# A change to a kernel

A Trainium2 kernel in raw Bass. Each change is traced through the code before it is run; then its result is given, and at the end why.

## The inputs

From the reference program:

~~~python
D_MODEL = 1024
BATCH = 1
SEQ = 256
DEPTH = 2
MIX_WIDTH = D_MODEL
SSD_HEADS = 8
SSD_HEAD_DIM = 64
SSD_INNER = SSD_HEADS * SSD_HEAD_DIM
SSD_GROUPS = 2
SSD_STATE = 128
SSD_CONV = 4
SSD_CHUNK = 256
SSD_XBC = SSD_INNER + 2 * SSD_GROUPS * SSD_STATE
SC_HEADS = 4
SC_HEAD_DIM = 64
SC_WIDTH = SC_HEADS * SC_HEAD_DIM
SC_CONV = 3
NSA_HEADS = 4
NSA_HEAD_DIM = 64
NSA_WIDTH = NSA_HEADS * NSA_HEAD_DIM
NSA_KV = NSA_HEAD_DIM
CMP_BLOCK = 32
CMP_STRIDE = 16
CMP_HIDDEN = 128
SEL_BLOCK = 64
SEL_TOPK = 16
SEL_LOCAL = 2
WINDOW = 512
Q_BLOCK = 128
ROPE_THETA = 10000.0
D_FF = 2752
FFN_CONV = 3
EPS = 1e-6
NEG = -1e30
FORCE = 1e9
IN_SIZES = (SSD_INNER, SSD_XBC, SSD_HEADS, SC_WIDTH, SC_WIDTH, SC_WIDTH, NSA_WIDTH,
            NSA_KV, NSA_KV, NSA_KV, NSA_KV, NSA_KV, NSA_KV, 3 * NSA_HEADS)
N_IN = sum(IN_SIZES)
GRID_W = 64
CTX_LEN = 256
N_MIXERS = 4
N_MOD = 9
D_FF_2 = 2816
ROPE_BASE = 10000.0
ROPE_DIM = 64
NEG_INF = -1e30
MLA_HEADS = 8
MLA_Q_RANK = 512
MLA_NOPE = 128
def setup_inputs(seed=0):
    out = dict(first_inputs(seed))
    for name, value in second_inputs(seed + 1).items():
        if name != "x":
            out[name + "_2"] = value
    return out
def setup_inputs(seed=0):
    import zlib
    import numpy as np
    out = dict(_drawn_inputs(seed))
    spreads = {}
    factors = {'ssd_d': 5.875,
     'ssd_norm_w': 3.509,
     'cmp_k_pos': 8.0,
     'cmp_v_pos': 8.0,
     'ffn_norm_w': 3.17,
     'ffn_conv_b': 3.16,
     'final_norm_w': 2.776,
     'mod_b_2': 2.872,
     'norm_g_2': 8.0,
     'final_norm_g_2': 2.802,
     'mla_q_norm_2': 8.0,
     'mla_kv_norm_2': 8.0,
     'swa_sink_2': 8.0}
    for name, (base, spread) in spreads.items():
        noise = np.random.default_rng([zlib.crc32(name.encode()), seed]).standard_normal(out[name].shape)
        drawn = base * np.exp(spread * noise) if base else spread * noise
        out[name] = jnp.asarray(drawn.astype(out[name].dtype))
    for name, factor in factors.items():
        out[name] = (out[name] * factor).astype(out[name].dtype)
    return out
~~~

## The kernel

This version passes the check below. Parts that the changes do not touch are left out, as marked.

~~~python
from contextlib import ExitStack
import concourse.bass as bass
import numpy as np
from concourse import mybir
F32 = mybir.dt.float32
F32R = mybir.dt.float32r
ALU = mybir.AluOpType
ACT = mybir.ActivationFunctionType
AXX = mybir.AxisListType.X
P = 128
DM = 1024
KD = DM // P
T = 256
EPS = 1e-6
NEG = -1e30
LAYERS = 2
HEADS, HDIM, GROUPS, STATE = 8, 64, 2, 128
# ... lines 18 to 23 left out
TM = HEADS + 64 + 64 + 12
U_KCVC, U_VCKC, U_KS, U_KW, U_Q, U_SCB, U_SCC, U_SCH, U_XBC, U_Z, U_TILES = 0, 1, 2, 3, 4, 6, 8, 10, 12, 20, 24
PAD = 3
UW = PAD + T
# ... lines 28 to 30 left out
RAW = 4
HALVES = 2
PANEL = 2048
# ... lines 34 to 50 left out
IN_ORDER = (0, 1, 3, 7, 8, 9, 10, 11, 12, 5, 6, 4)
IN_PANELS = len(IN_ORDER)
# ... lines 53 to 58 left out
SPLIT_AT = {}
# ... lines 60 to 65 left out
        SPLIT_AT[_at] = len(SPLIT_AT)
# ... lines 67 to 86 left out
FRONT = tuple(k * TM + T - TM for k in range(2, KD + 1, 2))
FRONT = tuple(zip((0,) + FRONT[:-1], FRONT))
FRONT_HALVES = ((0, FRONT[1][1]), (FRONT[1][1], FRONT[3][1]))
# ... lines 90 to 101 left out
def whole_norm(tiles, a=0, b=T):
# ... lines 103 to 107 left out
    out, at = {}, 0
# ... lines 109 to 112 left out
PARAMS, PARAM_W = table(
# ... lines 114 to 124 left out
        self.at = {}
    def take(self, name, n):
        base = self.at.get(name, 0)
        self.at[name] = base + n
        return base
# ... lines 130 to 152 left out
    at = KD * P if (name, n) == raws_of(name, 1)[-1] and name.endswith("_in") else 0
# ... lines 154 to 163 left out
def half_slot(name, n):
    return SPLIT_AT[name, n] % HALVES
def two_blocks(nc, xT, ctxT, params_d, consts_d, weights, out_d):
    ctx = ExitStack()
    with ctx:
        bytes_at = [nc.sbuf_base + 31 & ~31]
        def sb(name, shape, dt=F32, at=None):
            off = bytes_at[0] if at is None else at
            size = 4 * int(np.prod(shape[1:])) + 31 & ~31
            if at is None:
                bytes_at[0] += size
            assert off + size <= nc.sbuf_usable_end, name
            return nc.alloc_sbuf_tensor_at("sb_" + name, shape, dt, offset=off)
        sems = {}
        def S(name):
            if name not in sems:
                sems[name] = ctx.enter_context(nc.semaphore(name))
            return sems[name]
        raw = [sb(f"raw{s}", [P, PANEL]) for s in range(RAW)]
        w_hi = [sb(f"w_hi{s}", [P, PANEL], F32R) for s in range(HALVES)]
        w_lo = [sb(f"w_lo{s}", [P, PANEL], F32R) for s in range(HALVES)]
        res = sb("res", [P, KD, 2 * T])
        H = bytes_at[0]
        bytes_at[0] += 32768
        h_wide = [sb(f"h_{n}", [P, KD, 2 * T], F32R, at=H + 16384 * i) for i, n in enumerate(("hi", "lo"))]
        h_thin = [sb(f"hx_{n}", [P, KD, T], F32R, at=H + 8192 * i) for i, n in enumerate(("hi", "lo"))]
# ... lines 190 to 195 stand in the diff
        kvv = sb("kvv", [P, T], at=H + 28672)
        sct = sb("sct", [P, 2, T], at=H + 26624)
        M = bytes_at[0]
# ... lines 199 to 202 left out
        normed_f = sb("normed", [P, KD, 2 * T], at=M)
        first_squares = sb("first_squares", [P, KD, T], at=M + 16384)
        params = sb("params", [P, PARAM_W])
# ... lines 206 to 208 left out
        sq = sb("sq", [P, 2, 2 * T])
        sq_sum = sb("sq_sum", [P, 2 * T])
        eps = sb("eps", [P, 1])
        eps_squared = sb("eps_squared", [P, 1])
        first_gain = sb("first_gain", [P, KD])
# ... lines 214 to 219 stand in the diff
        sbS = sb("sbS", [P, 2, 512], at=A)
# ... lines 221 to 231 left out
        products = sb("products", [P, DM], at=A + 6144)
# ... lines 233 to 249 left out
        bank = [ctx.enter_context(nc.psum_tensor(f"bank{b}", [P, 512], F32)) for b in range(8)]
        def par(name, a=0, b=None):
            at, w = PARAMS[name]
            return params[:, at + a:at + (w if b is None else b)]
        def con(name, a=0, b=None):
            at, w = CONSTS[name]
            return consts[:, at + a:at + (w if b is None else b)]
# ... lines 257 to 261 left out
        U, at = region(0, U_TILES, UW)
        xc, at = region(at, 8, T)
        xdt, at = region(at, 2, INNER)
        yss = U[:, 0:4, PAD:UW]
        nsa_y = U[:, 4:6, PAD:UW]
        krq, at = region(at, 4, T)
        tm, at = region(at, 2, TM)
        acsT, at = region(at, T)
        nPCT, at = region(at, 2, P)
        lat_hi = sb("lat_hi", [P, 6, 512], F32R, at=M)
        lat_lo = [sb(f"lat_lo{i}", [P, 3, 512], F32R, at=H + 16384 * i + 10240) for i in range(2)]
        key_rope, at = region(6 * 512, 512)
# ... lines 274 to 284 left out
        sq_q, at = region(KD * 2 * T, 8, T)
        sq_qrot, at = region(at, 8, T)
        sq_k, at = region(at, SWA_KV, 512)
        sq_v, at = region(at, 4, T)
# ... lines 289 to 297 left out
        def h_of(N):
            return h_wide if N > T else h_thin
# ... lines 300 to 305 left out
        def mod(l, c, k, s):
            q = (l * N_MOD + c) * KD + k
            return modT[:, q, s:s + 1]
# ... lines 309 to 318 left out
        rstd_spread = bank[7][:, T:2 * T]
# ... lines 320 to 322 left out
        def in_bank(j):
            return bank[(j + 1) % 2 if j < 9 else 0]
# ... lines 325 to 332 left out
        def streams(n):
            return [(s, s * T) for s in range(n // T)]
        block = ctx.enter_context(nc.Block())
        @block.sync
        def _(sp):
            for q in (0, 2):
# ... lines 339 to 347 stand in the diff
                sp.wait_ge(S("raw_free"), k + 1)
                slot = raw_slot(name, n)
# ... lines 350 to 356 stand in the diff
            sp.wait_ge(S("stored"), 16 * (KD // 2))
# ... lines 358 to 374 left out
        def _(pe):
            tally = Tally()
            take = tally.take
            def mm(out, lhsT, rhs, start, stop):
                return nc.tensor.matmul(out, lhsT, rhs, start=start, stop=stop, skip_group_check=True)
            def mm3(out, w, x, start, stop):
                (wh, wl), (xh, xl) = w, x
                mm(out, wh, xh, start, False)
                mm(out, wh, xl, False, False)
                return mm(out, wl, xh, False, stop)
# ... lines 385 to 388 left out
            def panel(name, n):
                pe.wait_ge(S("raw_free"), RAW_AT[raws_of(name, n)[-1]] + 1 + RAW)
                slot = half_slot(name, n)
                return w_hi[slot], w_lo[slot]
# ... lines 393 to 405 left out
            def both(pair, *index):
                return tuple(x[index] for x in pair)
            def cols(w, a, n=P):
                return both(w, slice(None), slice(a, a + n))
# ... lines 410 to 422 left out
            def keep_clock(n):
                for _ in range(n):
                    mm(bank[1][:, 0:P], inv[512][:, :], inv[256][:, :], True, True)
            def sum_tokens(squares, start, stop):
                for b in range(2):
                    last = mm(token_sum(b), squares[:, b * P:(b + 1) * P], inv[1024][:, 0:4], start and b == 0, stop)
                return last
            def spread_rstd(i):
                pe.wait_ge(S("rstd_ready"), i + 1)
# ... lines 432 to 437 stand in the diff
                c = take("rms_done", 1)
                pe.wait_ge(S("rms_done"), c)
                pe.wait_ge(S("norm_sq"), b + KD - 1)
                pe.wait_ge(S("sq_added"), a + KD - 2)
# ... lines 442 to 474 left out
                def ready(k=K - 1):
                    pe.wait_ge(S("norm_split"), b + (k + 1) * per)
# ... lines 477 to 479 left out
                def ready(s, k=KD - 1):
                    pe.wait_ge(S("norm_split"), b + order.index(s) * KD + k + 1)
# ... lines 482 to 653 left out
            def mixers(l):
# ... lines 655 to 694 stand in the diff
                    o = in_bank(1)[:, t * T:(t + 1) * T]
# ... lines 696 to 699 left out
                    if t == 0:
                        panel(L + "_in", IN_ORDER[1])
# ... lines 702 to 716 stand in the diff
                            last.then_inc(S("panels_used"), 1)
                in_steps(32, 56)
                pe.wait_ge(S("consts_in"), 16)
                pe.wait_ge(S("in_evac"), e + 3)
# ... lines 721 to 895 left out
                last.then_inc(S("norm_sum"), 1)
                flips(3)
                pe.wait_ge(S("head_rstd_ready"), l + 1)
                for b in range(2):
                    last = mm(head_rstd[:, b * P:(b + 1) * P], rstd[:, b:b + 1].to_broadcast([P, P]), ident, True, True)
# ... lines 901 to 907 stand in the diff
                pe.wait_ge(S("nsa_out"), n0 + 4)
                for n in (2, 3):
                    ws[n] = panel(L + "_out", n)
                    if n == 3:
# ... lines 912 to 938 stand in the diff
# ... lines 939 to 1184 left out
        def _(act):
            take = Tally().take
            def run(out, in_, func, **kw):
                return nc.scalar.activation(out, in_, func, **kw)
            def panel_done(name, n):
                act.wait_ge(S("panels_used"), SPLIT_AT[name, n] + 1)
# ... lines 1191 to 1206 left out
                    def ahead():
                        if n < begun:
                            pass
                        elif n + 2 < count:
                            high(name, n + 2)
                        elif after and (n == count - 2 or not defer):
                            high(after, n + 2 - count)
# ... lines 1214 to 1222 left out
            def root_by_token(n):
                act.wait_ge(S("norm_sum"), n)
                sums = bank[7][:, 0:8].rearrange("p (b c) -> p b c", b=2)[:, :, 0]
                run(rstd[:, 0:2], sums, ACT.Sqrt, bias=eps[:, :]).then_inc(S("rms_done"), 1)
# ... lines 1227 to 1238 left out
            def second_high(i):
# ... lines 1240 to 1247 left out
                else:
                    if half == 0:
                        act.wait_ge(S(f"landed{raw_slot('l1_in', 2)}"), landed_value("l1_in", 2))
                    ks = slice(half * KD // 2, (half + 1) * KD // 2)
                    last = run(split_part("l1_in", 2, w_hi[s])[:, :, ks, :],
                               landed_part("l1_in", 2, raw[raw_slot("l1_in", 2)])[:, :, ks, :], ACT.Copy)
                    if half:
                        last.then_inc(S("high"), 1)
            def res_square(N, layers=False):
                run(root_warm[:, :], eps[:, :], ACT.Sqrt)
                b = take("res_done", KD)
# ... lines 1259 to 1273 stand in the diff
                a = take("sq_added", KD - 3)
                c = take("norm_sum", 2)
# ... lines 1276 to 1291 left out
            def enter(after, tools, shift, first=True, x_done=None, c_half=None):
# ... lines 1293 to 1324 left out
                for n in range(KD, 2 * KD):
# ... lines 1326 to 1367 stand in the diff
                def body(n, ahead):
# ... lines 1369 to 1509 left out
            def mixers(l):
                L = f"l{l}"
# ... lines 1512 to 1536 stand in the diff
                def silu_xbc(t):
                    act.wait_ge(S("xbc_conv"), x + t + 1)
                    run(xc[:, t, :], xc[:, t, :], ACT.Silu).then_inc(S("xbc_ready"), 1)
                def condition(i):
                    if l == 0:
                        rows = cond[:, :, :].rearrange("p s (q k) -> p s q k", k=KD)
                        act.wait_ge(S("cond_spread"), i + 1)
                        for j in range(4):
                            k, s = divmod(4 * i + j, 2)
# ... lines 1546 to 1553 stand in the diff
                        run(gate[:, :, :], tm[:, :, 136:148], ACT.Exp, scale=-1.0).then_inc(S("dt_exp"), 1)
                        run(ea[:, :], par(f"a_log{l}"), ACT.Exp).then_inc(S("dt_exp"), 1)
                act.wait_ge(S("raw_free"), RAW_AT[L + "_cmp", 1] + 1 + RAW)
                run(hid_parts[:, :], bank[6][:, 0:P], ACT.Copy).then_inc(S("hid_copied"), 1)
# ... lines 1558 to 1560 left out
# ... lines 1561 to 1573 stand in the diff
                evacuate(8)
# ... lines 1575 to 1577 left out
                def ssd_gap(t):
# ... lines 1579 to 1581 left out
                    for h2 in range(2):
                        hh, p, src = 2 * t + h2, decays[t % 2], bank[2 + 2 * (t % 2) + h2]
# ... lines 1584 to 1632 left out
# ... lines 1633 to 1639 stand in the diff
# ... lines 1640 to 1648 left out
# ... lines 1649 to 1655 stand in the diff
                copies(3)
                for i in range(2):
                    act.wait_ge(S("sc_ready"), 2 * l + i + 1)
                    run(h_thin[0][:, 4 + i, :], sct[:, i, :], ACT.Copy).then_inc(S("mix_high"), 1)
                high_y = take("ssd_scaled", 4)
                for k in range(4):
                    act.wait_ge(S("ssd_scaled"), high_y + k + 1)
                    run(h_thin[0][:, k, :], yss[:, k, :], ACT.Copy).then_inc(S("ssd_high"), 1)
                out(3)
# ... lines 1665 to 1680 stand in the diff
            ffn2_wide("m0a", "mla_down", (0, 3))
# ... lines 1682 to 1830 left out
        def _(dve):
# ... lines 1832 to 1834 left out
            def panel_done(name, n):
                dve.wait_ge(S("panels_used"), SPLIT_AT[name, n] + 1)
# ... lines 1837 to 1843 left out
            def front_low(name, i):
                if i == 0 and name == "l0_in":
                    dve.wait_ge(S("front_high"), 2)
                else:
                    dve.wait_ge(S("high"), SPLIT_AT[name, 0] + 1)
                if i:
                    dve.wait_ge(S("raw_free"), RAW_AT[name, 0] + RAW)
                s, at = half_slot(name, 0), slice(*FRONT_HALVES[i])
                V.tensor_tensor(w_lo[s][:, at], raw[raw_slot(name, 0)][:, at], w_hi[s][:, at].bitcast(F32),
                                ALU.subtract).then_inc(S("raw_free" if i else "front_low"), 1)
# ... lines 1854 to 1889 left out
                    def ahead():
                        if n + 2 < count:
                            low(name, n + 2)
                        elif after == "l1_in":
                            front_low(after, n + 2 - count)
                        elif after and (n == count - 2 or not defer):
                            low(after, n + 2 - count)
                        if n < count - 1 or not defer:
                            chunks(name, n)
# ... lines 1899 to 1906 left out
            def rms(K, N):
                c = take("rms_done", 1)
                dve.wait_ge(S("rms_done"), c + 1)
                link(V.reciprocal(rstd[:, 0:N], rstd[:, 0:N]))
            def rms_by_token(i):
                c = take("rms_done", 1)
# ... lines 1913 to 1931 stand in the diff
                    ins = V.tensor_tensor(lo, f, hi.bitcast(F32), ALU.subtract)
                else:
                    ins = V.scalar_tensor_tensor(lo, f, shift, hi.bitcast(F32), ALU.add, ALU.subtract)
                ins.then_inc(S("norm_split"), 1)
# ... lines 1936 to 2021 left out
            def down(name, N, after, gate_of=None, last=True):
                per = 2 * T // N
                def body(n, ahead):
                    if n % per == per - 1:
                        m = n // per
                        panel_done(name, n)
                        if pair_tile_of(name, m):
                            low_half = bank[4 + m % 2][:, T:2 * T]
                            link(V.scalar_tensor_tensor(res[:, m, 0:T], low_half, mod(*gate_of, m, 0), res[:, m, 0:T],
# ... lines 2031 to 2036 stand in the diff
# ... lines 2037 to 2177 left out
                def raw_low(k):
                    dve.wait_ge(S("norm_high"), b + k + 1)
                    hi, lo = (x[:, 0:T] for x in raw_of(k, gate_of))
                    V.scalar_tensor_tensor(lo, res[:, k, 0:T], gain(k), hi.bitcast(F32), ALU.mult,
                                           ALU.subtract).then_inc(S("norm_split"), 1)
# ... lines 2183 to 2243 left out
            def rope(out, x, rot, cos, sin, n, sem, work):
# ... lines 2245 to 2249 left out
                link(V.tensor_tensor(x2, x, c, ALU.mult))
# ... lines 2251 to 2263 stand in the diff
                if l:
# ... lines 2265 to 2272 left out
                def dt_biased():
                    dve.wait_ge(S("in_evac"), e + 1)
                    b2 = par(f"dt_bias{l}").unsqueeze(1).to_broadcast([P, 2, HEADS])
                    link(V.tensor_tensor(x.rearrange("p (b h) -> p b h", b=2), tm[:, :, 0:HEADS], b2, ALU.add))
                    V.scalar_tensor_tensor(dtw[:, 0, :], x, -1.0, x, ALU.mult, ALU.max).then_inc(S("dt_raw"), 1)
                def dt_soft():
# ... lines 2279 to 2293 left out
                    link(V.tensor_scalar(gate[:, :, :], gate[:, :, :], 1.0, None, ALU.add))
# ... lines 2295 to 2302 stand in the diff
                    link(V.tensor_tensor(xs, x, cos, ALU.mult))
                    return rs, xs
                def queries():
                    rs, xs = turned(U[:, U_Q:U_Q + 2, PAD:UW], 3)
# ... lines 2307 to 2312 stand in the diff
                        parts = ident.rearrange("p (c j n) -> p c j n", c=2, j=2)
                        V.memset(kc[:, :, :], 0.0)
                        V.tensor_tensor(pick[:, :, :], parts[:, :, 0, 0:N_CMP], parts[:, :, 1, 0:N_CMP], ALU.add)
# ... lines 2316 to 2323 stand in the diff
                    for c, kv in enumerate((kvr, kvv)):
# ... lines 2325 to 2339 left out
                def short_conv(t):
# ... lines 2341 to 2360 stand in the diff
                    mod_part("l1_in", IN_ORDER[1], 0)
# ... lines 2362 to 2370 stand in the diff
                conv(3)
# ... lines 2372 to 2376 left out
# ... lines 2377 to 2387 stand in the diff
                    V.tensor_copy(kc[rows, h2, :], bank[6][rows, 160:160 + N_CMP])
# ... lines 2389 to 2399 stand in the diff
                keep = con("cmp_keep").rearrange("p (b t) -> p b t", b=2)
# ... lines 2401 to 2474 left out
                out(1)
# ... lines 2476 to 2481 stand in the diff
                maxes(2)
# ... lines 2483 to 2485 left out
                maxes(3)
# ... lines 2487 to 2492 stand in the diff
                dve.wait_ge(S("rms_done"), roots + 1)
                V.reciprocal(rstd[:, 0:2], rstd[:, 0:2]).then_inc(S("head_rstd_ready"), 1)
# ... lines 2495 to 2503 left out
                for k in range(4):
                    dve.wait_ge(S("ssd_high"), y2 + k + 1)
                    V.tensor_tensor(h_thin[1][:, k, :], yss[:, k, :], h_thin[0][:, k, :].bitcast(F32),
                                    ALU.subtract).then_inc(S("mixed"), 1)
# ... lines 2508 to 2520 stand in the diff
            ffn2_wide("m0a", 0, 2, "mla_down", (0, 3))
# ... lines 2522 to 2679 left out
def tiles_of(w):
    K, M = w.shape
# ... lines 2682 to 2701 left out
        at, w = CONSTS[name]
# ... lines 2703 to 2718 left out
        put("cos" + name, np.tile(np.cos(ang), (4, 1)))
# ... lines 2720 to 2734 left out
    par = np.zeros((P, PARAM_W), np.float32)
    def put(name, v):
        at, w = PARAMS[name]
# ... lines 2738 to 2748 left out
        z, xbc, dt, scb, scc, sch, q, kc, vc, ks, vs, kw, vw, g = np.split(wi, cuts[:-1], axis=1)
# ... lines 2750 to 2819 left out
    for name, count, width, _ in STREAM:
# ... lines 2821 to 2829 left out
~~~

## The check

Each version is built for the chip and then run in the instruction-level simulator with its race detector on. The run must end, and the outputs must be finite and agree with the reference within bounds. A version can fail by a data race, a semaphore race, a deadlock, NaN or inf, wrong values, a read of memory that it has not written, or a refusal by the build. The simulator fills memory that was never written with NaN and refuses most reads of bytes that still belong to an earlier tile.

## Change 1, to the kernel above

~~~diff
--- before.py
+++ after.py
@@ -190,6 +190,7 @@
         raw_in = [sb(f"raw_{n}", [P, KD - 1, RAW_W], F32R, at=H + 16384 + 7232 * i) for i, n in enumerate(("hi", "lo"))]
         ropet = sb("ropet", [P, 2, 2 * T], at=H + 16384)
         cbT = sb("cbT", [P, GROUPS, 384], at=H + 20480)
+        turns = sb("turns", [P, 2, T], at=H + 20480)
         tpos = sb("tpos", [P, CMP_BLOCK * N_CMP + 20], at=H + 23552)
         tpos_of = tpos[:, 0:CMP_BLOCK * N_CMP].rearrange("p (c i n) -> p c i n", c=2, i=CMP_BLOCK // 2)
         kvr = sb("kvr", [P, T], at=H + 25600)
@@ -214,6 +215,7 @@
         root_warm = sb("root_warm", [P, 1])
         gate_shift = sb("gate_shift", [P, 2])
         rstd = sb("rstd", [P, 2 * T])
+        rstd_of, rstd_squared = rstd[:, T:2 * T], sq_sum[:, T:2 * T]
         inv = {n: sb(f"inv{n}", [P, P]) for n in (1024, 512, 256)}
         A = bytes_at[0]
         bytes_at[0] += 12288
@@ -339,9 +341,9 @@
                 sp.dma_start(res[:, 2 * q:2 * q + 2, 0:T], xT[:, 2 * q:2 * q + 2, :]).then_inc(S(f"x_in{q}"), 16)
             sp.sem_inc(S("raw_free"), RAW)
             for k, (name, n, width) in enumerate(ORDER):
-                if (name, n) == ("l0_in", 1):
+                if (name, n) == ("l0_in", IN_ORDER[3]):
                     sp.dma_start(params[:, KD:PARAM_W], params_d[:, KD:PARAM_W]).then_inc(S("params_in"), 16)
-                if (name, n) == ("l0_in", IN_ORDER[2]):
+                if (name, n) == ("l0_in", IN_ORDER[4]):
                     sp.dma_start(consts[:, P:CONST_W], consts_d[:, P:CONST_W]).then_inc(S("consts_in"), 16)
                 if (name, n) == ("l0_out", 0):
                     sp.dma_start(res[:, :, T:2 * T], ctxT).then_inc(S("ctx_in"), 16)
@@ -350,7 +352,10 @@
                 src = weights[name][n]
                 if name == "mod":
                     src = weights[name][n * P:(n + 1) * P].rearrange("q p k -> q (p k)")
-                sp.dma_start(raw[slot][:, 0:width], src[:, 0:width]).then_inc(S(f"landed{slot}"), 16)
+                begin = FRONT_HALVES[0][1] if k == 0 else 0
+                if begin:
+                    sp.dma_start(raw[slot][:, 0:begin], src[:, 0:begin]).then_inc(S("front_landed"), 16)
+                sp.dma_start(raw[slot][:, begin:width], src[:, begin:width]).then_inc(S(f"landed{slot}"), 16)
             for i in range(KD // 2):
                 sp.wait_ge(S("final_out"), 2 * i + 2)
                 sp.dma_start(out_d[:, 2 * i:2 * i + 2, :], normed_f[:, 2 * i:2 * i + 2, 0:T]).then_inc(S("stored"), 16)
@@ -432,6 +437,23 @@
                 for b in range(2):
                     last = mm(rstd_spread[:, b * P:(b + 1) * P], rstd[:, b:b + 1].to_broadcast([P, P]), ident, True, True)
                 last.then_inc(S("rstd_spread"), 1)
+            def first_sums():
+                for p in range(3):
+                    pe.wait_ge(S("first_added"), p + 1)
+                    sum_tokens(first_squares[:, 2 * p, :], p == 0, False)
+                pe.wait_ge(S("first_sq"), KD)
+                sum_tokens(first_squares[:, KD - 2, :], False, False)
+                sum_tokens(first_squares[:, KD - 1, :], False, True).then_inc(S("norm_sum"), 1)
+                take("rms_done", 1)
+            def token_sums():
+                b = take("norm_sq", KD)
+                a = take("sq_added", KD - 2)
+                c = take("rms_done", 1)
+                pe.wait_ge(S("rms_done"), c)
+                pe.wait_ge(S("sq_added"), a + KD - 2)
+                pe.wait_ge(S("norm_sq"), b + KD)
+                sum_tokens(sq_sum, True, False)
+                sum_tokens(sq[:, 1, :], False, True).then_inc(S("norm_sum"), 1)
             def norm_by_token(i, busy):
                 b = take("norm_sq", KD)
                 a = take("sq_added", KD - 2)
@@ -655,40 +677,34 @@
                 L = f"l{l}"
                 ready = split_input(T)
                 h = h_thin
-                e = take("in_evac", IN_PANELS)
-                scaled = KD * l
-                keep_clock(1 if l else 2)
-                for n, products in ((1, 2), (2, 2 if l else 1), (3, 1)):
-                    pe.wait_ge(S("norm_scaled"), scaled + n)
-                    keep_clock(products)
+                e = take("in_evac", 10)
+                q = take("in_scaled", 8)
+                front_high, front_low = w_hi[half_slot(L + "_in", 0)], w_lo[half_slot(L + "_in", 0)]
+                if l:
+                    pe.wait_ge(S("high"), SPLIT_AT[L + "_in", 0] + 1)
+                for k in range(KD):
+                    if l == 0 and k < KD - 2:
+                        pe.wait_ge(S("front_high"), k // 2 + 1)
+                    elif l == 0:
+                        pe.wait_ge(S("high"), 1)
+                    ready(k)
+                    for tb in range(2):
+                        o, x = bank[2 + tb][:, 0:T], both(h, slice(None), k, slice(tb * P, (tb + 1) * P))
+                        mm(o, x[0], front_high[:, k * TM:k * TM + T], k == 0, False)
+                        mm(o, x[1], front_high[:, k * TM:k * TM + T], False, False)
+                for k in range(KD):
+                    if l == 0 and k == 0:
+                        pe.wait_ge(S("front_low"), 1)
+                    if k == (0 if l else KD // 2):
+                        panel(L + "_in", 0)
+                    for tb in range(2):
+                        last = mm(bank[2 + tb][:, 0:T], h[0][:, k, tb * P:(tb + 1) * P],
+                                  front_low[:, k * TM:k * TM + T], False, k == KD - 1)
+                last.then_inc(S("panels_used"), 1)
                 if l == 0:
-                    front_high, front_low = w_hi[half_slot(L + "_in", 0)], w_lo[half_slot(L + "_in", 0)]
-                    for k in range(KD):
-                        if k < KD - 2:
-                            pe.wait_ge(S("front_high"), k // 2 + 1)
-                        else:
-                            pe.wait_ge(S("high"), 1)
-                        ready(k)
-                        for tb in range(2):
-                            o, x = bank[2 + tb][:, 0:T], both(h, slice(None), k, slice(tb * P, (tb + 1) * P))
-                            mm(o, x[0], front_high[:, k * TM:k * TM + T], k == 0, False)
-                            mm(o, x[1], front_high[:, k * TM:k * TM + T], False, False)
-                    for k in range(KD):
-                        if k == 0:
-                            pe.wait_ge(S("front_low"), 1)
-                        if k == KD // 2:
-                            panel(L + "_in", 0)
-                        for tb in range(2):
-                            last = mm(bank[2 + tb][:, 0:T], h[0][:, k, tb * P:(tb + 1) * P],
-                                      front_low[:, k * TM:k * TM + T], False, k == KD - 1)
+                    first_sums()
                 else:
-                    w = panel(L + "_in", 0)
-                    for k in range(KD):
-                        ready(k)
-                        for tb in range(2):
-                            last = mm3(bank[2 + tb][:, 0:T], both(h, slice(None), k, slice(tb * P, (tb + 1) * P)),
-                                       cols(w, k * TM, T), k == 0, k == KD - 1)
-                last.then_inc(S("panels_used"), 1)
+                    token_sums()
                 slot = half_slot(L + "_in", IN_ORDER[1])
                 pe.wait_ge(S("high"), SPLIT_AT[L + "_in", IN_ORDER[1]] + 1)
                 for t in range(2):
@@ -702,15 +718,24 @@
                     for k in range(KD):
                         at = (t * KD + k) * P
                         last = mm(o, w_lo[slot][:, at:at + P], h[0][:, k, :], False, k == KD - 1)
+                    if t == 0:
+                        if l == 0:
+                            pe.wait_ge(S("ident_in"), 16)
+                        spread_rstd(l)
                 last.then_inc(S("panels_used"), 1)
                 held = {}
+                def taken(i):
+                    if 3 <= i < 10 or i == 11:
+                        pe.wait_ge(S("in_scaled"), q + (i - 2 if i < 10 else 8))
+                    else:
+                        pe.wait_ge(S("in_evac"), e + min(i, 9) + 1)
                 def in_steps(a, b):
                     for i in range(a, b):
                         j, t, k = i // 16, i // 8 % 2, i % 8
                         if t == k == 0:
                             held[0] = panel(L + "_in", IN_ORDER[j])
                             if j >= 3:
-                                pe.wait_ge(S("in_evac"), e + (j if j > 9 else j - 1))
+                                taken(j - 1 if j > 9 else j - 2)
                         last = mm3(in_bank(j)[:, t * T:(t + 1) * T], cols(held[0], (t * KD + k) * P),
                                    both(h, slice(None), k), k == 0, k == KD - 1)
                         if t and k == KD - 1:
@@ -901,7 +926,7 @@
                 last.then_inc(S("head_rstd_spread"), 1)
                 product(3)
                 ws[0] = panel(L + "_out", 0)
-                pe.wait_ge(S("in_evac"), e + IN_PANELS)
+                taken(11)
                 out_part(0, MIXED)
                 ws[1] = panel(L + "_out", 1)
                 out_part(1, MIXED)
@@ -912,27 +937,13 @@
                         pe.wait_ge(S("res_done"), r + 2)
                     out_part(n, MIXED)
             pe.wait_ge(S("fills"), 5)
-            keep_clock(10)
-            for p in range(3):
-                pe.wait_ge(S("first_added"), p + 1)
-                sum_tokens(first_squares[:, 2 * p, :], p == 0, False)
-                keep_clock(2 if p < 2 else 1)
-            pe.wait_ge(S("first_sq"), KD - 1)
-            sum_tokens(first_squares[:, KD - 2, :], False, False)
-            pe.wait_ge(S("first_sq"), KD)
-            sum_tokens(first_squares[:, KD - 1, :], False, True).then_inc(S("norm_sum"), 1)
-            take("rms_done", 1)
-            keep_clock(2)
-            pe.wait_ge(S("ident_in"), 16)
-            spread_rstd(0)
+            keep_clock(14)
             for l in range(LAYERS):
                 mixers(l)
                 ffn1_raw(l)
                 if l == LAYERS - 1:
                     norm(KD, T, 1024, at=T)
                 down(f"l{l}_down", T, take("ff_mid", FF1_TILES))
-                if l < LAYERS - 1:
-                    norm_by_token(l + 1, 1)
             sums = ffn2_wide("m0a", first_norm(), order=(1, 0), sums_at=2)
             h = h_wide
             first_panels("mla_down", (0, 1), stream_input((0, 1)), sums)
@@ -1259,15 +1270,18 @@
                 c = take("norm_sum", 0)
                 one, _ = square_apart(KD, lambda k: res[:, k, 0:N], N, 7)
                 def tile(k):
+                    if layers and k == KD - 1:
+                        second_high(0)
                     act.wait_ge(S("res_done"), b + k + 1)
+                    if layers:
+                        run(h_thin[0][:, k, :], res[:, k, 0:T], ACT.Identity,
+                            scale=par("attn_norm1", k, k + 1)).then_inc(S("norm_high"), 1)
                     one(k)
-                    if k == KD - 1:
-                        if layers:
-                            second_high(0)
+                    if k == KD - 1 and layers:
+                        for i in range(1, 4):
+                            second_high(i)
+                    elif k == KD - 1:
                         root_by_token(c + 1)
-                        if layers:
-                            second_high(1)
-                            second_high(2)
                 return tile
             def square_by_stream():
                 run(root_warm[:, :], eps[:, :], ACT.Sqrt)
@@ -1326,42 +1340,15 @@
                     if n == KD and c_half:
                         c_half()
                     tile(n)
-            def high_input(N, shift=None, K=KD, between=None):
-                b = take("norm_scaled", K * (N // T))
-                h = h_of(N)[0]
-                n = 0
-                for k in range(K):
-                    for s, at in streams(N):
-                        n += 1
-                        act.wait_ge(S("norm_scaled"), b + n)
-                        if shift:
-                            last = run(h[:, k, at:at + T], normed_f[:, k, at:at + T], ACT.Identity,
-                                       bias=mod(*shift, k, s))
-                        else:
-                            last = run(h[:, k, at:at + T], normed_f[:, k, at:at + T], ACT.Copy)
-                        last.then_inc(S("norm_high"), 1)
-                        if between and n == 3:
-                            between()
             def first_input():
-                b = take("norm_scaled", KD)
                 slot, s = raw_slot("l0_in", 0), half_slot("l0_in", 0)
-                def front(i):
+                for i in range(4):
                     if i == 0:
+                        act.wait_ge(S("front_landed"), 16)
+                    if i == 2:
                         act.wait_ge(S(f"landed{slot}"), landed_value("l0_in", 0))
                     at = slice(*FRONT[i])
                     run(w_hi[s][:, at], raw[slot][:, at], ACT.Copy).then_inc(S("front_high" if i < 3 else "high"), 1)
-                def tiles(*ks):
-                    for k in ks:
-                        act.wait_ge(S("norm_scaled"), b + k + 1)
-                        run(h_thin[0][:, k, :], normed_f[:, k, 0:T], ACT.Copy).then_inc(S("norm_high"), 1)
-                front(0)
-                tiles(0)
-                front(1)
-                tiles(1, 2)
-                front(2)
-                tiles(3, 4)
-                front(3)
-                tiles(5, 6, 7)
             def down(name, N, after=None, last=True, begun=0):
                 per = 2 * T // N
                 tile = res_square(N, after == "l1_in") if last else take("res_done", KD)
@@ -1512,25 +1499,34 @@
                 if l == 0:
                     first_input()
                     high("l0_in", 1)
-                else:
-                    high_input(T, between=lambda: second_high(3))
-                e = take("in_evac", IN_PANELS)
+                    take("norm_sum", 1)
+                root_by_token(take("norm_sum", 0))
+                q = take("in_scaled", 8)
+                e = take("in_evac", 10)
                 x = take("xbc_conv", 8)
                 def evacuate(j):
                     n = IN_ORDER[j]
-                    panel_done(L + "_in", n)
                     src = in_bank(j)[:, :].rearrange("p (a t) -> p a t", a=2)
+                    u = U[:, 2 * n - 2:2 * n, PAD:UW]
+                    if 3 <= j < 9:
+                        act.wait_ge(S("in_scaled"), q + j - 2)
+                    else:
+                        panel_done(L + "_in", n)
                     if j == 0:
+                        act.wait_ge(S("rstd_ready"), l + 1)
                         for tb in range(2):
-                            last = run(tm[:, tb, :], bank[2 + tb][:, 0:TM], ACT.Copy)
+                            last = run(tm[:, tb, :], bank[2 + tb][:, 0:TM], ACT.Identity, scale=rstd[:, tb:tb + 1])
                     elif j == 1:
                         last = run(U[:, U_KCVC:U_KS + 1:2, PAD:UW], src, ACT.Copy)
+                    elif j in (7, 8):
+                        last = run(u, u, ACT.Silu)
+                    elif j in (2, 10):
+                        last = run(u, src, ACT.Copy)
                     else:
-                        last = run(U[:, 2 * n - 2:2 * n, PAD:UW], src, ACT.Silu if j in (7, 8) else ACT.Copy)
-                    for t in range(2) if 3 <= j < 7 else ():
-                        q = 2 * (j - 3) + t
-                        last = run(xc[:, q, :], src[:, t, :], ACT.Identity, scale=par(f"conv_w{l}", 4 * q + 3, 4 * q + 4),
-                                   bias=par(f"conv_b{l}", q, q + 1))
+                        for t in range(2):
+                            p = 2 * (j - 3) + t
+                            last = run(xc[:, p, :], u[:, t, :], ACT.Identity, scale=par(f"conv_w{l}", 4 * p + 3, 4 * p + 4),
+                                       bias=par(f"conv_b{l}", p, p + 1))
                     last.then_inc(S("in_evac"), 1)
                 def ahead(j):
                     high(*((L + "_in", IN_ORDER[j + 2]) if j + 2 < IN_PANELS else (L + "_out", j + 2 - IN_PANELS)))
@@ -1546,8 +1542,12 @@
                             last = run(rows[:, s, :, k], bank[7][:, j * P:(j + 1) * P], ACT.Silu, scale=float(DM))
                         last.then_inc(S("cond_act"), 1)
                 for j in range(6):
-                    evacuate(j)
-                    ahead(j)
+                    if j in (1, 2):
+                        evacuate(j)
+                        ahead(j)
+                    else:
+                        ahead(j)
+                        evacuate(j)
                     if j == 1:
                         act.wait_ge(S("dt_raw"), l + 1)
                         run(dtw[:, 1, :], dtw[:, 0, :], ACT.Exp, scale=-1.0).then_inc(S("dt_exp"), 1)
@@ -1561,13 +1561,13 @@
                 for t in range(4):
                     silu_xbc(t)
                 condition(0)
+                ahead(6)
                 evacuate(6)
-                ahead(6)
                 silu_xbc(4)
                 silu_xbc(5)
                 condition(1)
+                ahead(7)
                 evacuate(7)
-                ahead(7)
                 silu_xbc(6)
                 silu_xbc(7)
                 condition(2)
@@ -1633,7 +1633,6 @@
                 ahead(8)
                 ssd_gap(2)
                 ssd_exp(2)
-                evacuate(9)
                 ssd_gap(3)
                 ssd_exp(3)
                 ahead(9)
@@ -1649,7 +1648,7 @@
                 out(1)
                 copies(2)
                 run(root_warm[:, :], eps[:, :], ACT.Sqrt)
-                evacuate(11)
+                panel_done(L + "_in", IN_ORDER[11])
                 out(2)
                 nsa_high(0)
                 root_y()
@@ -1665,16 +1664,15 @@
                 nsa_high(1)
                 ahead(11)
                 project_raw(L + "_out", L + "_up", lambda k: par(f"ffn_norm{l}", k, k + 1))
+            act.dma_start(params[:, 0:KD], params_d[:, 0:KD]).then_inc(S("gain_in"), 16)
             for q in (1, 3):
                 act.dma_start(res[:, 2 * q:2 * q + 2, 0:T], xT[:, 2 * q:2 * q + 2, :]).then_inc(S(f"x_in{q}"), 16)
-            act.dma_start(params[:, 0:KD], params_d[:, 0:KD]).then_inc(S("gain_in"), 16)
             act.dma_start(consts[:, 0:P], consts_d[:, 0:P]).then_inc(S("ident_in"), 16)
             act.wait_ge(S("fills"), 5)
             run(root_warm[:, :], eps[:, :], ACT.Sqrt)
             for k in range(KD):
                 act.wait_ge(S(f"x_in{k // 2}"), 16)
                 run(first_squares[:, k, :], res[:, k, 0:T], ACT.Square).then_inc(S("first_sq"), 1)
-            root_by_token(take("norm_sum", 1) + 1)
             for l in range(LAYERS):
                 mixers(l)
                 ffn1(l, f"l{l + 1}_in" if l + 1 < LAYERS else "m0a_up0")
@@ -1913,19 +1911,28 @@
                 dve.wait_ge(S("rms_done"), c + 1)
                 V.reciprocal(rstd[:, 0:2], rstd[:, 0:2]).then_inc(S("rstd_ready"), 1)
                 dve.wait_ge(S("rstd_spread"), i + 1)
-            def low_input(i, gain, shift=None):
-                rms_by_token(i)
-                b = take("norm_high", KD)
-                done = take("norm_split", KD) + KD
-                for n in range(KD + 2):
+            def raw_low(l, k):
+                V.scalar_tensor_tensor(h_thin[1][:, k, :], res[:, k, 0:T], par(f"attn_norm{l}", k, k + 1),
+                                       h_thin[0][:, k, :].bitcast(F32), ALU.mult, ALU.subtract).then_inc(S("norm_split"), 1)
+            def first_input():
+                dve.wait_ge(S("gain_in"), 16)
+                for n in range(KD + 1):
                     if n < KD:
-                        V.scalar_tensor_tensor(normed_f[:, n, 0:T], res[:, n, 0:T], gain(n), rstd_spread, ALU.mult,
-                                               ALU.mult).then_inc(S("norm_scaled"), 1)
-                    if n >= 2:
-                        k = n - 2
-                        dve.wait_ge(S("norm_high"), b + k + 1)
-                        input_low(normed_f[:, k, 0:T], h_thin, k, slice(0, T), shift and mod(*shift, k, 0))
-                return done
+                        dve.wait_ge(S(f"x_in{n // 2}"), 16)
+                        V.tensor_scalar(h_thin[0][:, n, :], res[:, n, 0:T], par("attn_norm0", n, n + 1), None,
+                                        ALU.mult).then_inc(S("first_high"), 1)
+                    if n:
+                        dve.wait_ge(S("first_high"), n)
+                        raw_low(0, n - 1)
+                front_low("l0_in", 0)
+                front_low("l0_in", 1)
+                for p in range(3):
+                    dve.wait_ge(S("first_sq"), 2 * p + 2)
+                    out = first_squares[:, 2 * p, :]
+                    V.tensor_tensor(out, out, first_squares[:, 2 * p + 1, :], ALU.add).then_inc(S("first_added"), 1)
+            def second_input(k):
+                dve.wait_ge(S("norm_high"), take("norm_high", 1) + 1)
+                raw_low(1, k)
             def input_low(f, h, k, at, shift):
                 hi, lo = (x[:, k, at] for x in h)
                 if shift is None:
@@ -2031,6 +2038,8 @@
                                                         ALU.mult, ALU.add))
                         add_tile(m, N, gate_of)
                     ahead()
+                    if after == "l1_in" and n % per == per - 1 and n >= per:
+                        second_input(m - 1)
                 sweep(name, KD * per, body, after, defer=last)
             def ffn1(l, after):
                 name = f"l{l}"
@@ -2251,13 +2260,16 @@
                 V.tensor_tensor(out, r, x2, ALU.add).then_inc(S(sem), 1)
                 dve.wait_ge(S(sem), take(sem, 1) + 1)
             def mixers(l):
-                split_done = low_input(l, lambda k: par(f"attn_norm{l}", k, k + 1))
+                split_done = take("norm_split", KD) + KD
                 if l == 0:
-                    front_low("l0_in", 0)
-                    front_low("l0_in", 1)
-                    dve.wait_ge(S("params_in"), 16)
+                    first_input()
+                else:
+                    second_input(KD - 1)
                 low(f"l{l}_in", 1)
-                e = take("in_evac", IN_PANELS)
+                e, scaled = take("in_evac", 10), take("in_scaled", 8)
+                roots = take("rms_done", 1)
+                dve.wait_ge(S("rms_done"), roots + 1)
+                V.reciprocal(rstd[:, 0:2], rstd[:, 0:2]).then_inc(S("rstd_ready"), 1)
                 dve.wait_ge(S("norm_split"), split_done)
                 V.memset(tpos[:, CMP_BLOCK * N_CMP:], 0.0)
                 link(V.memset(U[:, U_SCC:U_Z, 0:PAD], 0.0))
@@ -2295,8 +2307,8 @@
                     link(V.reciprocal(gate[:, :, :], gate[:, :, :]))
                 def turned(x, bank_at):
                     r = bank[bank_at][:, :].rearrange("p (a t) -> p a t", a=2)
-                    sin = con("sin1").unsqueeze(1).to_broadcast([P, 2, T])
-                    cos = con("cos1").unsqueeze(1).to_broadcast([P, 2, T])
+                    sin = turns[:, 0, :].unsqueeze(1).to_broadcast([P, 2, T])
+                    cos = turns[:, 1, :].unsqueeze(1).to_broadcast([P, 2, T])
                     rs = ropet[:, 0, :].rearrange("p (a t) -> p a t", a=2)
                     xs = ropet[:, 1, :].rearrange("p (a t) -> p a t", a=2)
                     V.tensor_tensor(rs, r, sin, ALU.mult)
@@ -2307,6 +2319,8 @@
                     link(V.tensor_tensor(krq[:, 2:4, :], rs, xs, ALU.add))
                 def keys():
                     dve.wait_ge(S("consts_in"), 16)
+                    V.tensor_tensor(turns[:, 0, :], con("sin1"), rstd_of, ALU.mult)
+                    link(V.tensor_tensor(turns[:, 1, :], con("cos1"), rstd_of, ALU.mult))
                     dve.wait_ge(S("rotated"), l + 1)
                     rs, xs = turned(U[:, U_KCVC:U_KS + 1:2, PAD:UW], 2)
                     if l == 0:
@@ -2316,8 +2330,9 @@
                     low_rows, high_rows = halves
                     V.tensor_tensor(kvr[low_rows, :], rs[low_rows, 0, :], xs[low_rows, 0, :], ALU.add)
                     V.tensor_tensor(kvr[high_rows, 0:T - 1], rs[low_rows, 0, 1:T], xs[low_rows, 0, 1:T], ALU.add)
-                    V.tensor_copy(kvv[low_rows, :], U[high_rows, U_KCVC, PAD:UW])
-                    V.tensor_copy(kvv[high_rows, 0:T - 1], U[high_rows, U_KCVC, PAD + 1:UW])
+                    V.tensor_tensor(kvv[low_rows, :], U[high_rows, U_KCVC, PAD:UW], rstd_of[high_rows, :], ALU.mult)
+                    V.tensor_tensor(kvv[high_rows, 0:T - 1], U[high_rows, U_KCVC, PAD + 1:UW], rstd_of[high_rows, 1:T],
+                                    ALU.mult)
                     V.tensor_tensor(krq[:, 0, :], rs[:, 1, :], xs[:, 1, :], ALU.add)
                     V.tensor_tensor(krq[low_rows, 1, :], rs[high_rows, 1, :], xs[high_rows, 1, :], ALU.add)
                     link(V.tensor_tensor(krq[high_rows, 1, :], rs[low_rows, 1, :], xs[low_rows, 1, :], ALU.add))
@@ -2341,20 +2356,33 @@
                     cc = U[:, U_SCC + t, :]
                     w = par(f"sc_w{l}", 3 * t, 3 * t + 3)
                     o = sct[:, t, :]
-                    dve.wait_ge(S("in_evac"), e + 11)
+                    dve.wait_ge(S("in_evac"), e + 10)
                     link(V.tensor_tensor(cc[:, PAD:UW], cc[:, PAD:UW], U[:, U_SCH + t, PAD:UW], ALU.mult))
                     link(V.tensor_scalar(o, cc[:, 3:3 + T], w[:, 2:3], None, ALU.mult))
                     link(V.scalar_tensor_tensor(o, cc[:, 2:2 + T], w[:, 1:2], o, ALU.mult, ALU.add))
                     link(V.scalar_tensor_tensor(o, cc[:, 1:1 + T], w[:, 0:1], o, ALU.mult, ALU.add))
                 def short_gate(t):
-                    dve.wait_ge(S("in_evac"), e + IN_PANELS)
+                    dve.wait_ge(S("in_scaled"), scaled + 8)
                     V.tensor_tensor(sct[:, t, :], sct[:, t, :], U[:, U_SCB + t, PAD:UW], ALU.mult).then_inc(S("sc_ready"), 1)
+                def spread_in():
+                    dve.wait_ge(S("rstd_spread"), l + 1)
+                    link(V.tensor_copy(rstd_of, rstd_spread))
+                    V.tensor_tensor(rstd_squared, rstd_of, rstd_of, ALU.mult)
+                def scale_in(j):
+                    n = IN_ORDER[j]
+                    panel_done(f"l{l}_in", n)
+                    x = (rstd_squared if j == 9 else rstd_of).unsqueeze(1).to_broadcast([P, 2, T])
+                    V.tensor_tensor(U[:, 2 * n - 2:2 * n, PAD:UW], in_bank(j)[:, :].rearrange("p (a t) -> p a t", a=2), x,
+                                    ALU.mult).then_inc(S("in_scaled"), 1)
                 def in_low(j):
                     low(f"l{l}_in", IN_ORDER[j])
-                dt_biased()
                 in_low(2)
                 if l:
                     mod_part("l1_in", IN_ORDER[0], 1)
+                else:
+                    dve.wait_ge(S("params_in"), 16)
+                dt_biased()
+                spread_in()
                 in_low(3)
                 dt_soft()
                 if l:
@@ -2362,9 +2390,11 @@
                     mod_part("l1_in", IN_ORDER[1], 1)
                 in_low(4)
                 keys()
+                scale_in(3)
                 in_low(5)
                 queries()
                 conv(0)
+                scale_in(4)
                 in_low(6)
                 conv(1)
                 conv(2)
@@ -2377,11 +2407,13 @@
                 last.then_inc(S("acs_ready"), 1)
                 if l == 0:
                     conditions(0, 4)
+                scale_in(5)
                 in_low(7)
                 if l == 0:
                     conditions(4, 8)
                 conv(4)
                 conv(5)
+                scale_in(6)
                 ck = take("cmp_kv", 1)
                 dve.wait_ge(S("cmp_kv"), ck + 1)
                 for h2, rows in enumerate(halves):
@@ -2389,11 +2421,13 @@
                 V.tensor_copy(vc[:, :], bank[6][0:N_CMP, 192:256]).then_inc(S("kv_ready"), 1)
                 if l == 0:
                     conditions(8, 12)
+                scale_in(7)
                 in_low(8)
                 conv(6)
                 conv(7)
                 if l == 0:
                     conditions(12, 16)
+                scale_in(8)
                 d, n0 = 4 * l, 4 * l
                 causal = con("causal").rearrange("p (b t) -> p b t", b=2)
                 cadd = con("cmp_add").rearrange("p (b t) -> p b t", b=2)
@@ -2476,6 +2510,7 @@
                 if l:
                     probs(0)
                 mats(3)
+                scale_in(9)
                 out(2)
                 maxes(1)
                 out(3)
@@ -2487,6 +2522,7 @@
                 short_conv(0)
                 short_conv(1)
                 probs(3)
+                scale_in(11)
                 low(f"l{l}_out", 0)
                 mixed_low(2)
                 roots = take("rms_done", 1)
@@ -2508,13 +2544,6 @@
                 mixed_low(3)
                 low(f"l{l}_out", 1)
                 project_raw(f"l{l}_out", f"l{l}_up", lambda k: par(f"ffn_norm{l}", k, k + 1), at=out_bank)
-            for p in range(3):
-                dve.wait_ge(S("first_sq"), 2 * p + 2)
-                out = first_squares[:, 2 * p, :]
-                V.tensor_tensor(out, out, first_squares[:, 2 * p + 1, :], ALU.add).then_inc(S("first_added"), 1)
-            dve.wait_ge(S("gain_in"), 16)
-            for q in range(KD // 2):
-                dve.wait_ge(S(f"x_in{q}"), 16)
             for l in range(LAYERS):
                 mixers(l)
                 ffn1(l, f"l{l + 1}_in" if l + 1 < LAYERS else "m0a_up0")
~~~

### Trace

1. Hunks, in order.
- `turns` [P,2,T] is placed at H+20480.
- The names `rstd_of` (rstd columns T:2T) and `rstd_squared` (sq_sum T:2T) are added.
- SP: the params and consts DMAs move one panel later, and panel 0 is cut at 700 with `front_landed`.
- PE: `first_sums` and `token_sums` are added. The projection uses an unnormalised h, `spread_rstd(l)` sits inside panel j=1, and `taken` guards banks 0/1.
- ACT: `res_square` writes h_thin, `high_input` is gone, `root_by_token` moves, `evacuate` uses `in_scaled`, and evacuations 9 and 11 are dropped.
- DVE: `raw_low`, `first_input`, `second_input`, `spread_in` and `scale_in` are added. `in_evac` is now taken as 10 everywhere.

2. `turns` is 2048 bytes, H+20480 to H+22528. `ropet` is 4096 bytes and ends at H+20480, and tpos starts at H+23552. Only `cbT` (3072 bytes) and `raw_in` overlap. Could cbT be written while `queries()` reads turns? Its writer is left out. If it comes from the B and C tiles (xc 4 to 7), these need conv(4) onward, queued after `queries()`, whose last add is linked. The dataflow points that way.

3. Front panel. FRONT ends are 404, 700, 996, 1292, so `begin` = 700. ACT waits `front_landed` 16 and converts 0:404 and 404:700. At i=2 it waits for landed. `front_low(0)` waits `front_high` 2 and reads 0:700. `front_low(1)` waits high 1. All bytes are covered.

4. `first_input` on DVE. n=0 waits gain_in and x_in0, writes h_thin[0][0] and increments `first_high`. n=1 writes tile 1, waits `first_high` 1, then `raw_low(0,0)` increments norm_split to 1. n=8 only runs `raw_low(0,7)`, giving 8. PE `ready(k)` waits k+1, so the high tile is complete too. `first_high` has one writer and one waiter on one queue.

5. Does the start-up chain close? ACT does its squares, four fronts, high(1), then root on norm_sum 1. DVE does the splits, front_low twice, three `first_added`, low(1), then waits `rms_done`. PE does j=0 and `first_sums`, so norm_sum is 1. ACT roots, DVE takes the reciprocal, and PE passes `spread_rstd(0)` after the t=0 products of j=1, whose low panel DVE finished before its wait. No cycle.

6. first_squares lies at M+16384 to M+24576, under U tiles 15 to 23. The DVE memset of pads of `U_SCC:U_Z` comes after `rms_done`, hence after PE read the squares. ACT and DVE fill U later still. No early overwrite.

7. Bank 7 columns T:2T are now read by `spread_in`, later than before. Could a cond spread overwrite them? PE panel j=3 needs `in_low(3)`, issued after the linked copy in `spread_in`. Anything after `in_steps(32, 56)` is therefore ordered. The copy also brings ident_in to DVE through `rstd_spread`, which `keys()` needs since the old wait was removed.

8. Removed params wait: it now stands before `dt_biased()`. ACT reads a_log only after `dt_raw`, and conv weights later. SP issues params before panel k=3 and consts before k=4, if ORDER holds no other panel between; these need `raw_free` of at most 4, preset by `sem_inc`. The consumers wait on the semaphores in any case.

9. Counts. Evacuations 0 to 8 and 10 give 10. scale_in on 3 to 9 and 11 gives 8. j=3: `taken(1)` is e+2, bank 0. j=5: `taken(3)` is q+1. j=9: `taken(7)` is q+5, the last user of bank 0. j=10: `taken(9)` is q+7. j=11: `taken(10)` is e+min(10,9)+1 = e+10. `taken(11)` is q+8. Each is the right previous occupant.

10. Same-engine read: `short_conv` reads SCC written by `scale_in(9)`. It waits e+10; ACT evacuation 10 waits for panel 10, and PE entered panel 10 only after q+7. That closes it. `rstd_squared` is unlinked, but many linked instructions follow before `scale_in(9)`.

11. Cycle around `conditions(0, 4)`: it precedes `scale_in(5)`, while ACT `condition(0)` follows evacuation 5, which waits q+3. If `conditions` waited for `cond_act` 1, nothing would move. ACT's `scale=float(DM)` indicates that PE spreads through the 1/1024 matrix a product prepared by DVE, so `conditions` is the producer. Its body is left out, and no printed line makes it wait.

12. `scale_in(9)` follows `mats(3)`, while the old ACT evacuation 9 preceded `ssd_gap(3)`. If PE placed panel 10 before the gap-3 spread, it would deadlock. PE's order is left out, so this stays a risk without evidence.

13. Layer 1. ACT tile(k) waits res_done k+1, writes h_thin[0][k] and increments norm_high. DVE at n=3,5..15 calls second_input(0..6), and mixers adds 7: eight takes and eight increments. DVE has already done `ahead()`, so PE's next panel is available and ACT can reach tile m-1. h_thin's earlier readers on PE are products before the down products. The place of the mids is left out; ff2 fills H with h_wide, which points to M.

14. `second_high(0)` now precedes the wait for res_done of tile 7, which used to imply l0_down panel 15 was used. Whether it waits for `panels_used` itself is in lines left out. It writes w_hi of that slot, so an own wait is required.

15. `token_sums`: rms_done c, six adds, eight squares; sq[1] holds tile 7. ACT's take of norm_sum with 0 gives the value after square_apart's own take, also left out. For l=0 it gives 1.

16. Algebra. tm takes a per-token scale. Spread rstd varies by column. Rotation commutes with it, so scaled cos and sin are right. kvv's shifted half uses `rstd_of[high_rows, 1:T]` against PAD+1. SCC gets rstd squared and SCH none, and the product is right. SCB is scaled before `short_gate`, xbc before conv and z before Silu.

17. Operands: `scale_in` has one PSUM input. The kvv inputs both start at partition 64. ACT scales are [P,1].

18. Weighing: no printed line shows a fault. The riskiest new access is the late bank 7 read, closed by `in_low(3)` after `link(V.tensor_copy(rstd_of, rstd_spread))`. The remaining doubt is `second_high(0)` and PE's order around panel 10. The forecast is a pass.

Verdict before the run: it passes the check (chance of passing: 72 in 100).

### Result

The version passed the check. It also gave the right result on a Trainium2 chip.

## Why change 1 passed

A near version failed with a data race:

~~~text
RaceCondition: Single-core race (core 0)
READ(sb_mid_72) without proper synchronization with prior op WRITE(sb_mid_72) which is DVE instruction #262, but this READ is only synchronized with DVE instructions through #255.
Prior Instruction I-19309 : DVE TensorTensor wait:S[panels_used]>=12 out=[dt.float32@sb_mid_72_set+1557:[[11264, 128], [259, 2], [1, 256]]] in=[dt.float32@bank0_set:[[512, 128], [1, 512]], dt.float32@sb_rstd_86_set+256:[[512, 128], [0, 2], [1, 256]]] op=AluOpType.mult  update:S[in_scaled]++1
[cut]
~~~

From that version to this one:

~~~diff
--- before.py
+++ after.py
@@ -2363,4 +2363,5 @@
                     link(V.scalar_tensor_tensor(o, cc[:, 1:1 + T], w[:, 0:1], o, ALU.mult, ALU.add))
                 def short_gate(t):
+                    dve.wait_ge(S("in_scaled"), scaled + 8)
                     V.tensor_tensor(sct[:, t, :], sct[:, t, :], U[:, U_SCB + t, PAD:UW], ALU.mult).then_inc(S("sc_ready"), 1)
                 def spread_in():
~~~

The easiest place to break was `short_gate`. Before the change ACT's `evacuate(11)` wrote the SCB tiles, and DVE waited with `dve.wait_ge(S("in_evac"), e + IN_PANELS)`. Now `scale_in(11)` writes them on DVE, the engine that reads them.

The near version lacked only `dve.wait_ge(S("in_scaled"), scaled + 8)`. Its message names a write at `sb_mid_72_set+1557`. As 1557 = 6·259 + 3, this is U tile 6, `U_SCB`, past its pad of 3. The write waits `panels_used` >= 12, reads bank0 and the upper half of `rstd`, and increments `in_scaled`: it is layer 0's `scale_in(11)`, DVE #262. The READ's own instruction is cut. The one line that differs stands directly before `short_gate`'s read of `U_SCB` and removes the race, which points to that read, synchronised only through #255.

The message sets the checker's rule: program order on DVE does not cover a read after a write. The Trainium skill's VectorE page likewise says the DRAIN does not make this safe without a semaphore. The restored wait is exact: `scale_in` runs for 3 to 9 and 11, eight increments a layer. The same page measured one intervening DVE op as enough to remove the stale read, and `scale_in(11)` is followed by more DVE work, so the near version's harm on a chip is open (not run).

The trace in hindsight. The pass was foreseen, but the decisive pair was not examined. Step 10 tested the same-engine read of SCC after `scale_in(9)` and passed over SCB after `scale_in(11)`. Step 9 came nearest: eight `in_scaled` increments, which makes `scaled + 8` the right value.

Step 1 is false where it says that the params and consts DMAs "move one panel later". They move two: params from `IN_ORDER[1]` (panel 1) to `IN_ORDER[3]`, and consts from `IN_ORDER[2]` to `IN_ORDER[4]`. Step 8 uses the right places in `IN_ORDER`, but in `ORDER` they are k=4 and k=5.

Step 2 is false: "Only `cbT` (3072 bytes) and `raw_in` overlap". The low half of `h_wide` spans H+16384 to H+32768 and also covers `turns`.

Steps 2, 11, 12, 13, 14 and 15 leaned on left-out lines. The result settles that neither the conditions cycle of step 11 nor the panel 10 order of step 12 deadlocks, and that the checker found no race from the early `second_high(0)` of step 14.

To carry over. When the last writer of a tile moves onto the engine that reads it, make sure that a wait or an explicit drain covers the new writer (a wait on its semaphore, or a chain through other engines as in step 10), and check every reader of each moved tile, not just one.
